# A change to a kernel

A Trainium2 kernel in raw Bass. Each change is traced through the code before it is run; then its result is given, and at the end why.

## The inputs

From the reference program:

~~~python
D_MODEL = 1024
BATCH = 1
SEQ = 512
DEPTH = 2
GRID_W = 64
CTX_LEN = 256
EPS = 1e-6
ATTN_Q_BLOCK = 128
NA_HEADS = 4
NA_HEAD_DIM = 64
NA_WIN_H = 8
NA_WIN_W = 16
NA_WIDTH = NA_HEADS * NA_HEAD_DIM
MLA_HEADS = 4
MLA_Q_RANK = 256
MLA_KV_RANK = 128
MLA_NOPE_DIM = 64
MLA_ROPE_DIM = 32
MLA_V_DIM = 64
MLA_WIDTH = MLA_HEADS * MLA_V_DIM
ROPE_THETA = 10000.0
GLA_HEADS = 4
GLA_DK = 64
GLA_DV = 128
GLA_KW = GLA_HEADS * GLA_DK
GLA_VW = GLA_HEADS * GLA_DV
GLA_GATE_RANK = 16
GLA_TAU = 16.0
GLA_CHUNK = 64
N_BRANCH = 3
N_EXPERTS = 16
EXPERT_FF = 1024
EC_CAPACITY = 2
IN_SIZES = (NA_WIDTH, NA_WIDTH, NA_WIDTH,
            MLA_Q_RANK, MLA_KV_RANK, MLA_ROPE_DIM,
            GLA_KW, GLA_KW, GLA_VW, GLA_GATE_RANK, GLA_GATE_RANK, GLA_VW,
            D_MODEL, D_MODEL, D_MODEL)
D_IN = sum(IN_SIZES)
kernel_name = 'hybrid_na_mla_gla_ec_diffusion_block'
_drawn_inputs = setup_inputs
def setup_inputs(seed: int = 0) -> dict:
    key = jax.random.key(seed)
    ks = iter(jax.random.split(key, 32))
    def nrm(shape, std):
        return jax.random.normal(next(ks), shape, jnp.float32) * std
    def gain(shape):
        return 1.0 + nrm(shape, 0.02)
    D = D_MODEL
    return {
        'x': nrm((BATCH, SEQ, D), 1.0),
        'c': nrm((BATCH, D), 1.0),
        'ctx': nrm((BATCH, CTX_LEN, D), 1.0),
        'c_ctx': nrm((D,), 1.0),
        'ada_w': nrm((DEPTH, D, 6 * D), 0.5 * D ** -0.5),
        'ada_b': nrm((DEPTH, 6 * D), 0.01),
        'norm1': gain((DEPTH, D)),
        'norm2': gain((DEPTH, D)),
        'w_in': nrm((DEPTH, D, D_IN), D ** -0.5),
        'na_rpb': nrm((DEPTH, NA_HEADS, 2 * NA_WIN_H - 1, 2 * NA_WIN_W - 1), 0.1),
        'mla_q_norm': gain((DEPTH, MLA_Q_RANK)),
        'mla_w_uq': nrm((DEPTH, MLA_Q_RANK, MLA_HEADS * (MLA_NOPE_DIM + MLA_ROPE_DIM)), MLA_Q_RANK ** -0.5),
        'mla_kv_norm': gain((DEPTH, MLA_KV_RANK)),
        'mla_w_ukv': nrm((DEPTH, MLA_KV_RANK, MLA_HEADS * (MLA_NOPE_DIM + MLA_V_DIM)), MLA_KV_RANK ** -0.5),
        'gla_w_af': nrm((DEPTH, GLA_GATE_RANK, GLA_KW), GLA_GATE_RANK ** -0.5),
        'gla_b_af': 1.0 + nrm((DEPTH, GLA_KW), 0.5),
        'gla_w_ab': nrm((DEPTH, GLA_GATE_RANK, GLA_KW), GLA_GATE_RANK ** -0.5),
        'gla_b_ab': 1.0 + nrm((DEPTH, GLA_KW), 0.5),
        'gla_o_norm': gain((DEPTH, GLA_DV)),
        'w_br_a': nrm((DEPTH, NA_WIDTH, D), NA_WIDTH ** -0.5),
        'w_br_b': nrm((DEPTH, MLA_WIDTH, D), MLA_WIDTH ** -0.5),
        'w_br_c': nrm((DEPTH, GLA_VW, D), GLA_VW ** -0.5),
        'w_out': nrm((DEPTH, D, D), D ** -0.5),
        'moe_router': nrm((DEPTH, D, N_EXPERTS), D ** -0.5),
        'moe_w_gate': nrm((DEPTH, N_EXPERTS, D, EXPERT_FF), D ** -0.5),
        'moe_w_up': nrm((DEPTH, N_EXPERTS, D, EXPERT_FF), D ** -0.5),
        'moe_w_down': nrm((DEPTH, N_EXPERTS, EXPERT_FF, D), EXPERT_FF ** -0.5),
        'final_norm': gain((D,)),
    }
def setup_inputs(seed=0):
    import zlib
    import numpy as np
    out = dict(_drawn_inputs(seed))
    spreads = {}
    factors = {'ada_b': 4.844,
     'norm1': 7.158,
     'norm2': 6.112,
     'na_rpb': 8.0,
     'mla_q_norm': 8.0,
     'mla_kv_norm': 8.0,
     'gla_o_norm': 8.0,
     'final_norm': 3.116}
    for name, (base, spread) in spreads.items():
        noise = np.random.default_rng([zlib.crc32(name.encode()), seed]).standard_normal(out[name].shape)
        drawn = base * np.exp(spread * noise) if base else spread * noise
        out[name] = __import__('jax').numpy.asarray(drawn.astype(out[name].dtype))
    for name, factor in factors.items():
        out[name] = (out[name] * factor).astype(out[name].dtype)
    return out
~~~

## The kernel

This version passes the check below. Parts that the changes do not touch are left out, as marked.

~~~python
from contextlib import ExitStack
import numpy as np
# ... lines 3 to 8 stand in the diff
P = 128
D = 1024
KD = D // P
SEQ, CTX = 512, 256
TOK = SEQ + CTX
NT = TOK // P
CT = CTX // P
# ... lines 16 to 24 left out
C = 64
NCH = TOK // C
RANK = 16
# ... lines 28 to 33 stand in the diff
O_NAQK, O_NAV, O_DQ, O_DKV = 0, 512, 768, 1024
O_GQK, O_GV, O_GA, O_OG, O_M = 1184, 1696, 2208, 2240, 2752
DMLA = QR + KVR + ROPE
K_ID, K_TRI, K_IOTA, K_WIN, K_COS, K_SIN, K_ONE = 0, 128, 384, 448, 512, 640, 768
K_ALL = 896
LAT, CX = slice(CTX, TOK), slice(0, CTX)
# ... lines 40 to 55 left out
        for half, pos in enumerate((tok // GRID_W, tok % GRID_W)):
# ... lines 57 to 63 left out
def hybrid_kernel(nc, a, out):
    ctx = ExitStack()
    with ctx:
        def sb(name, shape):
            return ctx.enter_context(nc.sbuf_tensor(name, shape, F32))
        def sem(name):
            return ctx.enter_context(nc.semaphore(name))
        def sems(name):
            return [sem(f"{name}{l}") for l in range(DEPTH)]
        KB = 256
        x_sb = sb("x_sb", [P, NT, D])
# ... lines 75 to 81 stand in the diff
        modT = sb("modT", [P, 48, 2])
        scl = sb("scl", [P, 2, KD, 2])
        router = sb("router", [P, KD, E])
        st = sb("st", [P, 64])
        stm = sb("stm", [P, 4, 8])
        mst = sb("mst", [P, 4, 12])
        top8 = sb("top8", [P, 2, 8])
        turn_s = sb("turn_s", [P, 2, NT, GE])
        hTf = hT[:, :, :].rearrange("p a b -> p (a b)")
        oTf = oT[:, :, :].rearrange("p a b -> p (a b)")
        ringf = ring[:, :, :].rearrange("p a b -> p (a b)")
        def carve(flat, kb, *dims):
            n = int(np.prod(dims))
            v = flat[:, int(kb * KB):int(kb * KB) + n]
            if len(dims) == 1:
                return v
            names = "abcd"[:len(dims)]
            return v.rearrange(f"p ({' '.join(names)}) -> p {' '.join(names)}",
                               **{c: d for c, d in zip(names, dims)})
        ar = arena[:, :]
        ident = cst[:, K_ID:K_ID + P]
# ... lines 103 to 105 left out
        ones = cst[:, K_ONE:K_ONE + P]
        xn1 = carve(ar, 0, NT, D)
        xn2 = carve(oTf, 0, NT, D)
# ... lines 109 to 141 left out
        qT, kT = carve(ar, 0, H, TOK), carve(ar, 32, H, TOK)
        mv = carve(ar, 12, NT, H, DH)
        prob = carve(ar, 78, 2, TOK)
        probT = carve(ar, 84, 2, NT, P)
        o_tok = carve(ar, 90, NT, 256)
        yT = carve(ar, 0, KD, TOK)
        w_br = carve(ar, 24, KD, D)
# ... lines 149 to 163 stand in the diff
        selT_l, selT_c = carve(ringf, 21, 2, SEQ), carve(ringf, 25, CTX)
        gate5 = carve(ringf, 26, D)
        aff = sb("aff", [P, NT, E])
        slot = sb("slot", [P, NT, E])
        fin_row = carve(ar, 0, D)
        fin = carve(ar, 4, SEQ // P, D)
        ps = [ctx.enter_context(nc.psum_tensor(f"ps{i}", [P, 512], F32)) for i in range(8)]
        rpb_scratch = [nc.dram_tensor(f"rpb_scratch{l}", [H * 15, PADW], F32, kind="Internal").ap()
# ... lines 172 to 244 left out
        m_up, m_sig, m_ok = sem("m_up"), sem("m_sig"), sem("m_ok")
        diag_ok, grow_up, grow_ok = sem("diag_ok"), sem("grow_up"), sem("grow_ok")
        y_up, y_ok = sem("y_up"), sem("y_ok")
# ... lines 248 to 259 stand in the diff
        started = sem("started")
        NJ = [sum(len(v) for v in projections(l).values()) for l in range(DEPTH)]
        NSEG = [len(segments(l)) for l in range(DEPTH)]
        NQ = [len(q_tiles(l)) for l in range(DEPTH)]
        UNITS = [H * n for n in NQ]
        NORMS = [n for l in range(DEPTH) for n in (NT, NQ[l])] + [SEQ // P]
# ... lines 266 to 272 left out
        def tile(t):
            return slice(t * P, (t + 1) * P)
# ... lines 275 to 284 left out
        def before(name, l):
            if name in ATTENTION:
                return sum(ATTENTION[name](i // 2) for i in range(l))
            return sum(COUNTS[name](i) if callable(COUNTS[name]) else COUNTS[name] for i in range(l))
        ATTENTION = {n: lambda l: UNITS[l] for n in ("s_up", "s_max", "s_exp", "p_up", "p_dve", "o_up", "o_ok")}
        ATTENTION |= {"p_act": lambda l: H * (NT - CT), "oT_up": lambda l: NQ[l], "oT_ok": lambda l: NQ[l]}
        TURNS = E // GE
        COUNTS = {
# ... lines 293 to 295 left out
            "z_up": 8, "z_act": 8, "z_dve": 8, "sp_ok": 4, "g_scan": 4, "g_exp": 8, "ke_ok": 4, "ke_up": 8, "ke_tok_ok": 8,
            "kv_up": 2 * KV_STEPS, "state_ok": 2 * KV_STEPS, "go_copied": lambda l: 2 * NQ[l],
            "mla_n": NT, "mlaT_up": lambda l: 2 * NSEG[l] + 2, "mlaT_ok": lambda l: 2 * NSEG[l] + 2,
# ... lines 299 to 306 stand in the diff
                                  "mla_root", "lg_up", "aff_exp", "aff_sh", "aff_ok", "affT_up", "top_ok", "slot_up",
                                  "slot_ok")}
        COUNTS |= {n: lambda l: UNITS[l] for n in ("a_up", "a_ok", "go_up")}
        COUNTS |= {n: lambda l: NQ[l] for n in ("go_ok", "goT_up", "goT_ok", "og_silu", "go_ms", "go_root")}
        COUNTS |= {n: lambda l: 24 * NSEG[l] for n in ("m_up", "m_sig", "m_ok")}
# ... lines 312 to 314 left out
        def _(sp):
            sp.dma_start(cst[:, :], a["constants"]).then_inc(cst_in, 16)
            sp.dma_start(x_sb[:, 0:CT, :], a["ctx"][0].rearrange("(t p) d -> p t d", p=P)).then_inc(x_in, 16)
            sp.dma_start(x_sb[:, CT:NT, :], a["x"][0].rearrange("(t p) d -> p t d", p=P)).then_inc(x_in, 16)
            def slot_read(l, i):
                kind, what = ring_loads(l)[i]
                if kind == "ada":
                    sp.wait_ge(ada_used, 12 * l + i + 1)
                elif kind == "m":
                    sp.wait_ge(m_up, before("m_up", l) + 3 * NSEG[l] * (what + 1))
# ... lines 325 to 340 stand in the diff
                    if i >= 2:
                        slot_read(l, i - 2)
                    if l and i == 0:
                        sp.wait_ge(x_ok, before("x_ok", l - 1) + moe_done(l - 1))
# ... lines 345 to 353 left out
                sp.wait_ge(y_ok, before("y_ok", l) + 2 * NQ[l])
                expert_loads(l, 0, True)
                with sp.Fori(1, TURNS) as g:
                    expert_loads(l, g, False)
            sp.wait_ge(fin_ok, SEQ // P)
            sp.dma_start(out[0].rearrange("(t p) d -> p t d", p=P), fin).then_inc(stored, 16)
            sp.wait_ge(stored, 16)
# ... lines 361 to 366 stand in the diff
                rows = ((R_AB, 48, a["ada_b"][l]), (R_N1, 8, a["norm1"][l]), (R_N2, 8, a["norm2"][l]), (R_C, 8, a["c"][0]),
                        (R_CC, 8, a["c_ctx"]), (R_QN, 2, a["mla_q_norm"][l]), (R_KVN, 1, a["mla_kv_norm"][l]),
                        (R_ON, 1, a["gla_o_norm"][l]), (R_BF, 2, a["gla_b_af"][l]), (R_BB, 2, a["gla_b_ab"][l]))
                for r, n, src in rows:
                    pool.dma_start(vecs[r:r + n, :], src.rearrange("(r c) -> r c", c=P)).then_inc(vec_in, 16)
# ... lines 372 to 380 left out
                for half in range(2):
                    for h in range(H):
                        src = bass.AP(rpb_scratch[l].tensor, (h * 15 + 1 - half) * PADW, [[1, 64], [PADW, 14], [1, 64]])
                        pool.dma_start(bias_raw[64 * half:64 * half + 64, h, :, :], src).then_inc(bias_in, 16)
# ... lines 385 to 393 left out
            pool.wait_ge(x_ok, before("x_ok", DEPTH - 1) + moe_done(DEPTH - 1))
            fn = a["final_norm"]
            pool.dma_start(fin_row, bass.AP(fn.tensor, fn.offset, [[0, P], [1, D]])).then_inc(fin_in, 16)
        @block.tensor
        def _(pe):
            mm, tr = nc.tensor.matmul, nc.tensor.transpose
# ... lines 400 to 403 left out
            def project(l, name):
                w = ring_entry(l, name, WIDTH[name])
                jobs = projections(l)[name]
                for i, (c0, width, kind, where, _, _) in enumerate(jobs):
# ... lines 408 to 410 left out
                    for k in range(KD):
                        if kind == "F":
                            size = where.stop - where.start
# ... lines 414 to 474 left out
            def chunk_states(l):
                pe.wait_ge(ke_tok_ok, before("ke_tok_ok", l) + 8)
                pe.wait_ge(z_dve, before("z_dve", l) + 8)
                for i in range(KV_STEPS):
                    for d in range(2):
                        c = order(d)[i]
                        t, r = c // 2, C * (c % 2)
                        bank = ps[4 + 2 * d + i % 2]
# ... lines 483 to 589 left out
            def latent_heads(l):
# ... lines 591 to 603 left out
                def up(t):
# ... lines 605 to 629 left out
            def merge(l):
                pe.wait_ge(wbr_in, before("wbr_in", l) + 48)
                q = 0
                for j in range(KD):
                    w = ring_entry(l, "m", 3 * P, j)
                    for seg in segments(l):
                        size = seg.stop - seg.start
                        for b, kts in enumerate(((0, 1), (2, 3), (4, 5, 6, 7))):
                            if q >= 4:
                                pe.wait_ge(m_ok, before("m_ok", l) + q - 3)
# ... lines 640 to 646 left out
                pe.wait_ge(m_ok, before("m_ok", l) + q)
                for n in range(4 * NSEG[l]):
# ... lines 649 to 651 left out
                    mm(ps[n % 2][:, :], ones, diag.rearrange("p a b -> p (a b)"), start=True, stop=True).then_inc(grow_up, 1)
                pe.wait_ge(wout_in, before("wout_in", l) + 16)
                q = 0
                for t in q_tiles(l):
                    for half in range(2):
                        if q >= 4:
                            pe.wait_ge(y_ok, before("y_ok", l) + q - 3)
# ... lines 659 to 663 left out
                pe.wait_ge(y_ok, before("y_ok", l) + q)
                pe.wait_ge(grow_ok, before("grow_ok", l) + 4 * NSEG[l])
            def route(l):
# ... lines 667 to 669 left out
                last.then_inc(lg_up, 1)
                pe.wait_ge(aff_ok, before("aff_ok", l) + 1)
                for t in q_tiles(l):
                    bank, at = (ps[1], t - CT) if t >= CT else (ps[2], t)
                    last = tr(bank[0:E, tile(at)], aff[:, t, :], ident)
                last.then_inc(affT_up, 1)
                pe.wait_ge(top_ok, before("top_ok", l) + 1)
                for t in q_tiles(l):
                    last = tr(ps[3][:, t * E:(t + 1) * E], slotT[0:E, tile(t)], ident[0:E, 0:E])
# ... lines 679 to 698 stand in the diff
                        for t in range(4):
                            last = tr(ps[6 + p][:, tile(t)], selw_l[:, t, 2 * p:2 * p + 2, :].rearrange("p a b -> p (a b)"), ident)
                        last.then_inc(selT_up, 1)
                    if has_ctx:
# ... lines 703 to 742 stand in the diff
                        for half in range(2):
                            if q >= 4:
                                pe.wait_ge(x_ok, before("x_ok", l) + g * nq + (q - 3))
                            cols = slice(512 * half, 512 * half + 512)
# ... lines 747 to 751 left out
                            last.then_inc(sc_up, 1)
# ... lines 753 to 775 left out
        def _(act):
            do = nc.scalar.activation
            own = [0]
            def link(ins):
                own[0] += 1
                ins.then_inc(act_own, 1)
                act.wait_ge(act_own, own[0])
            def copies(l, name):
                for i, (_, width, kind, where, dst, scale) in enumerate(projections(l)[name]):
                    n = first_job(l, name) + i
                    if n % 2 == 0:
                        act.wait_ge(proj_up, before("proj_up", l) + n + 1)
                        m, size = (width, where.stop - where.start) if kind == "F" else (P, width)
                        do(dst, ps[n % 4][0:m, 0:size], ACT.Copy, scale=scale).then_inc(proj_act, 1)
# ... lines 790 to 802 left out
            def attention(l, i):
# ... lines 804 to 806 left out
                def exps(u):
# ... lines 808 to 813 left out
                    if t >= CT:
                        src = s_bias[:, u % 2, :] if i == 0 else ps[2 * (u % 2)][:, :]
# ... lines 816 to 830 left out
            for l in range(DEPTH):
# ... lines 832 to 893 left out
                for f in range(3):
                    for seg in ((LAT, CX) if f == 2 else segments(l)):
                        act.wait_ge(mlaT_up, before("mlaT_up", l) + n + 1)
                        dst = dkvnT[:, seg] if f == 2 else dqnT[:, f, seg]
                        do(dst, ps[n % 4][:, 0:seg.stop - seg.start], ACT.Copy, scale=col(R_QN + f)).then_inc(mlaT_ok, 1)
                        n += 1
                q0 = q_tiles(l)[0]
                for t in range(NT):
# ... lines 902 to 910 left out
                    do(mv[:, t, :, :], kv[:, :, DH:128], ACT.Copy).then_inc(q_nope, 1)
# ... lines 912 to 917 left out
                for j in range(KD):
                    for seg in segments(l):
                        size = seg.stop - seg.start
                        for b in range(3):
                            act.wait_ge(m_up, before("m_up", l) + q + 1)
                            if q >= 2:
                                act.wait_ge(m_ok, before("m_ok", l) + q - 1)
                            do(sig[q % 2][:, 0:size], ps[2 * (q % 4)][:, 0:size], ACT.Sigmoid).then_inc(m_sig, 1)
                            q += 1
                n = 0
                for i in range(2):
                    for s in range(NSEG[l]):
                        for half in range(2):
                            act.wait_ge(grow_up, before("grow_up", l) + n + 1)
                            cols = slice(512 * half, 512 * half + 512)
                            if i == 0:
                                do(gate_row[:, s, cols], ps[n % 2][:, :], ACT.Copy).then_inc(grow_ok, 1)
                            else:
                                r = slice(0, CAPL) if s == 0 else slice(CAPL, CAPL + CAPC)
                                do(gate5[r, cols], ps[n % 2][r, :], ACT.Copy).then_inc(grow_ok, 1)
                            n += 1
                act.wait_ge(y_ok, before("y_ok", l) + 2 * NQ[l])
                squares(2 * l + 1, xn2)
                modulate(l, 1)
# ... lines 942 to 979 stand in the diff
        def _(dve):
            v = nc.vector
            own = [0]
            def link(ins):
                own[0] += 1
                ins.then_inc(dve_own, 1)
                dve.wait_ge(dve_own, own[0])
            def copies(l, name):
                for i, (_, width, kind, where, dst, scale) in enumerate(projections(l)[name]):
                    n = first_job(l, name) + i
                    if n % 2:
                        dve.wait_ge(proj_up, before("proj_up", l) + n + 1)
                        m, size = (width, where.stop - where.start) if kind == "F" else (P, width)
                        v.tensor_scalar(dst, ps[n % 4][0:m, 0:size], scale, None, ALU.mult).then_inc(proj_dve, 1)
            def root(s):
                t0 = NT - NORMS[s]
                dve.wait_ge(nrm_ss, sum(NORMS[:s + 1]))
                v.tensor_scalar(st[:, 8 + t0:8 + NT], st[:, t0:NT], 1.0 / D, EPS, ALU.mult, ALU.add).then_inc(nrm_ms, 1)
# ... lines 998 to 1000 left out
            def scaled(s, xn):
                for t in range(root(s), NT):
                    v.tensor_scalar(xn[:, t, :], x_sb[:, t, :], st[:, 24 + t:25 + t], None, ALU.mult).then_inc(xn_ok, 1)
            def modulate(l, i):
                s = 2 * l + i
                if CTX_NORMS[s]:
                    for k in range(KD):
                        dve.wait_ge(hc_up, KD * sum(CTX_NORMS[:s]) + k + 1)
                        v.tensor_scalar(hT[:, k, CX], ps[4 + k % 2][:, 0:CTX], scl[:, i, k, 1:2], modT[:, 24 * i + k, 1:2],
                                        ALU.mult, ALU.add).then_inc(h_ctx, 1)
# ... lines 1011 to 1065 left out
            for l in range(DEPTH):
# ... lines 1067 to 1113 left out
                for i in range(KV_STEPS):
                    for d in range(2):
                        c, nxt = order(d)[i], order(d)[i + 1]
# ... lines 1117 to 1158 left out
                v.tensor_scalar(mst[:, 1, 6:12], mst[:, 0, 6:12], 1.0 / QR, EPS, ALU.mult, ALU.add).then_inc(mla_ms, 1)
# ... lines 1160 to 1197 left out
                for j in range(KD):
                    for seg in segments(l):
                        size = seg.stop - seg.start
                        for b in range(3):
                            dve.wait_ge(m_sig, before("m_sig", l) + q + 1)
                            br = ps[2 * (q % 4) + 1][:, 0:size]
# ... lines 1204 to 1211 stand in the diff
                dve.wait_ge(m_ok, before("m_ok", l) + q)
                n = 0
                for i in range(2):
                    for s in range(NSEG[l]):
                        for half in range(2):
# ... lines 1217 to 1219 left out
                            v.tensor_tensor(diag, ident.unsqueeze(1).to_broadcast([P, 4, P]),
                                            modT[:, m0:m0 + 4, s:s + 1].to_broadcast([P, 4, P]), ALU.mult).then_inc(diag_ok, 1)
# ... lines 1222 to 1224 left out
                for t in q_tiles(l):
                    for half in range(2):
                        cols = slice(512 * half, 512 * half + 512)
# ... lines 1228 to 1235 stand in the diff
                modulate(l, 1)
                dve.wait_ge(lg_up, before("lg_up", l) + 1)
                nt = NT - q0
                lg = ps[0][:, q0 * E:NT * E].rearrange("p (t e) -> p t e", e=E)
                link(v.tensor_reduce(st[:, 48 + q0:48 + NT], lg, AX_X, ALU.max))
                v.tensor_tensor(aff[:, q0:NT, :], lg, st[:, 48 + q0:48 + NT].unsqueeze(2).to_broadcast([P, nt, E]), ALU.subtract
# ... lines 1242 to 1245 left out
                v.tensor_tensor(aff[:, q0:NT, :], aff[:, q0:NT, :], st[:, 56 + q0:56 + NT].unsqueeze(2).to_broadcast([P, nt, E]),
                                ALU.mult).then_inc(aff_ok, 1)
# ... lines 1248 to 1256 left out
                cols = slice(q0 * P, TOK)
                link(v.tensor_scalar(chosen[0:E, cols], work[0:E, cols], 0.0, None, ALU.is_lt))
                for seg in segs:
                    last = v.tensor_tensor_scan(slotT[0:E, seg], ones[0:E, 0:1].to_broadcast([E, seg.stop - seg.start]),
                                                chosen[0:E, seg], 0.0, ALU.mult, ALU.add)
                link(last)
                link(v.tensor_tensor(slotT[0:E, cols], slotT[0:E, cols], chosen[0:E, cols], ALU.mult))
                v.tensor_scalar(slotT[0:E, cols], slotT[0:E, cols], 1.0, None, ALU.subtract).then_inc(top_ok, 1)
                dve.wait_ge(slot_up, before("slot_up", l) + 1)
# ... lines 1266 to 1274 stand in the diff
                    for t in range(q0, NT):
                        dst, i, cap = (sel_l, t - CT, CAPL) if t >= CT else (sel_c, t, CAPC)
                        last = v.tensor_tensor(dst[:, i, :, :], iota[:, 0:cap].unsqueeze(1).to_broadcast([P, GE, cap]),
                                               turn_s[:, 0, t, :].unsqueeze(2).to_broadcast([P, GE, cap]), ALU.is_equal)
                    last.then_inc(turn_own, 1)
                    dve.wait_ge(turn_own, before("turn_own", l) + g * 3 + 3)
                    for t in range(q0, NT):
                        src, dst, i, cap = (sel_l, selw_l, t - CT, CAPL) if t >= CT else (sel_c, selw_c, t, CAPC)
# ... lines 1283 to 1322 stand in the diff
                            cols = slice(512 * half, 512 * half + 512)
                            dve.wait_ge(sc_up, before("sc_up", l) + g * nq + (q + 1))
                            v.tensor_tensor(x_sb[:, t, cols], x_sb[:, t, cols], ps[q % 4][:, :], ALU.add).then_inc(x_ok, 1)
# ... lines 1326 to 1346 left out
~~~

## The check

Each version is built for the chip and then run in the instruction-level simulator with its race detector on. The run must end, and the outputs must be finite and agree with the reference within bounds. A version can fail by a data race, a semaphore race, a deadlock, NaN or inf, wrong values, a read of memory that it has not written, or a refusal by the build. The simulator fills memory that was never written with NaN and refuses most reads of bytes that still belong to an earlier tile. The race detector takes semaphore waits and drains, with what follows from them, as order. Queue order serves between TensorE's matmuls and transposes, except in the row-tile case below; on another engine it does not order a compute instruction's write after an earlier compute instruction's read, whatever the distance. It also counts as data races, when nothing orders them, two engines on one PSUM bank and 32-partition quadrant, reads included; two matmuls from different row tiles of one tiling mode into one bank and quadrant; and two Pool instructions in which different Q7 cores both read or both write the same 16 partitions, the cores being counted from each operand's start partition. A wait on an engine's compute instruction covers its earlier compute instructions. Most reads of SBUF or PSUM bytes last written under another tensor's name are refused, padding included.

## Change 1, to the kernel above

~~~diff
--- before.py
+++ after.py
@@ -3,6 +3,7 @@
 import concourse.bass as bass
 from concourse import mybir
 F32 = mybir.dt.float32
+F32R = mybir.dt.float32r
 ALU = mybir.AluOpType
 ACT = mybir.ActivationFunctionType
 AX_X = mybir.AxisListType.X
@@ -28,6 +29,20 @@
 E = 16
 CAPL, CAPC = 2 * SEQ // E, 2 * CTX // E
 GE = 4
+ROWS = CAPL + CAPC
+GRAIN = 4
+SLOTS = 3
+def turn_loads():
+    gate_up = [[(j, m, half, part) for half in range(2) for m in ("gate", "up") for part in range(2)] for j in range(GE)]
+    down = [[(j, "down", half, part) for half in range(2) for part in range(2)] for j in range(GE)]
+    out = list(gate_up[0])
+    for j in range(GE):
+        out += (gate_up[j + 1] if j + 1 < GE else []) + down[j]
+    return out
+LOADS = turn_loads()
+PER_TURN = len(LOADS)
+def used(j, matrix, half):
+    return SLOTS + LOADS.index((j, matrix, half, 1)) + 1
 NEG = -1.0e30
 WIN = 31
 PADW = 2 * GRID_W - 1
@@ -75,7 +90,14 @@
         hT = sb("hT", [P, KD, TOK])
         oT = sb("oT", [P, KD, TOK])
         ring = sb("ring", [P, 2, 16 * KB])
-        arena = sb("arena", [P, 96 * KB])
+        with nc.sbuf_tensor("arena", [P, 96 * KB], F32) as arena:
+            pass
+        def sbr(name, shape):
+            return ctx.enter_context(nc.sbuf_tensor(name, shape, F32R))
+        w_hi, w_lo = sbr("w_hi", [P, SLOTS, GRAIN, 512]), sbr("w_lo", [P, SLOTS, GRAIN, 512])
+        xg_hi, xg_lo = sbr("xg_hi", [P, KD, GE, ROWS]), sbr("xg_lo", [P, KD, GE, ROWS])
+        hidT_hi, hidT_lo = sbr("hidT_hi", [P, KD, ROWS]), sbr("hidT_lo", [P, KD, ROWS])
+        rest = sb("rest", [P, 18 * KB])
         cst = sb("cst", [P, K_ALL])
         vT = sb("vT", [P, R_ALL])
         silc = sb("silc", [P, 2, KD])
@@ -149,15 +171,14 @@
         w_out = carve(ar, 56, KD, D)
         gate_row = carve(ar, 88, 2, D)
         sig = [carve(ringf, 12, SEQ), carve(ringf, 14, SEQ)]
-        part = carve(ringf, 30, SEQ)
+        branch = carve(ringf, 30, SEQ)
         diag = carve(ringf, 30, 4, P)
-        ex = [carve(ar, 16 * i, KD, 512) for i in range(6)]
+        w_in_slot = [carve(ar, 78, GRAIN, 512), carve(ar, 86, GRAIN, 512), carve(hTf, 16, GRAIN, 512)]
         affT, work = carve(hTf, 0, TOK), carve(hTf, 3, TOK)
         chosen, slotT = carve(hTf, 6, TOK), carve(hTf, 9, TOK)
-        xg = carve(hTf, 0, KD, GE, CAPL + CAPC)
-        ye_l, ye_c = carve(hTf, 12, 2, D), carve(hTf, 20, D)
+        ye_l, ye_c = carve(hTf, 0, 2, D), carve(hTf, 8, D)
+        xg_sum = carve(hTf, 12, 2, GE * ROWS)
         hid = carve(ringf, 0, D)
-        hidT = carve(ringf, 4, KD, CAPL + CAPC)
         g_act = carve(ringf, 7, 2, 512)
         sel_l, selw_l = carve(ringf, 11, 4, GE, CAPL), carve(ringf, 15, 4, GE, CAPL)
         sel_c, selw_c = carve(ringf, 19, CT, GE, CAPC), carve(ringf, 20, CT, GE, CAPC)
@@ -248,12 +269,14 @@
         lg_up, aff_exp, aff_sh, aff_ok, affT_up, top_ok, slot_up, slot_ok = (
             sem("lg_up"), sem("aff_exp"), sem("aff_sh"), sem("aff_ok"), sem("affT_up"), sem("top_ok"),
             sem("slot_up"), sem("slot_ok"))
-        ex_in = [sem(f"ex_in{i}") for i in range(6)]
+        ex_in = [sem(f"ex_in{i}") for i in range(SLOTS)]
+        w_hi_ok, w_lo_ok, w_used = sem("w_hi_ok"), sem("w_lo_ok"), sem("w_used")
         sel_ok, selT_up, selT_ok = sem("sel_ok"), sem("selT_up"), sem("selT_ok")
-        xg_up, xg_act, xg_dve = sem("xg_up"), sem("xg_act"), sem("xg_dve")
-        gu_up, gu_silu, hid_ok = sem("gu_up"), sem("gu_silu"), sem("hid_ok")
+        xg_up, xg_sum_ok, xg_hi_ok, xg_lo_ok = sem("xg_up"), sem("xg_sum_ok"), sem("xg_hi_ok"), sem("xg_lo_ok")
+        xg_zero = sem("xg_zero")
+        gu_silu, hid_ok = sem("gu_silu"), sem("hid_ok")
         hidT_up, hidT_act, hidT_dve = sem("hidT_up"), sem("hidT_act"), sem("hidT_dve")
-        ye_up, ye_ok, sc_up, x_ok = sem("ye_up"), sem("ye_ok"), sem("sc_up"), sem("x_ok")
+        ye_ok, sc_up, x_ok = sem("ye_ok"), sem("sc_up"), sem("x_ok")
         fin_in, fin_ok, stored = sem("fin_in"), sem("fin_ok"), sem("stored")
         dve_own, act_own = sem("dve_own"), sem("act_own")
         turn_own = sem("turn_own")
@@ -299,8 +322,9 @@
             "qk_up": NT, "q_nope": NT, "qk_tok": NT, "qkT_up": NT, "qkT_act": lambda l: NQ[l], "qkT_dve": NT,
             "y_up": lambda l: 2 * NQ[l], "y_ok": lambda l: 2 * NQ[l],
             "sel_ok": TURNS, "selT_up": lambda l: TURNS * (1 + NSEG[l]), "selT_ok": lambda l: TURNS * (1 + NSEG[l]),
-            "xg_up": 8 * TURNS, "xg_act": 4 * TURNS, "xg_dve": 4 * TURNS, "gu_up": 4 * E, "gu_silu": 2 * E, "hid_ok": 2 * E,
-            "hidT_up": 2 * E, "hidT_act": E, "hidT_dve": E, "ye_up": 2 * E, "ye_ok": 2 * E, "turn_own": 3 * TURNS,
+            "xg_up": KD * TURNS, "xg_sum_ok": KD * TURNS, "xg_hi_ok": KD * TURNS, "xg_lo_ok": KD * TURNS,
+            "w_hi_ok": PER_TURN * TURNS, "w_lo_ok": PER_TURN * TURNS, "w_used": PER_TURN * TURNS,
+            "gu_silu": 2 * E, "hid_ok": 2 * E, "hidT_up": 2 * E, "hidT_act": 2 * E, "hidT_dve": 2 * E, "ye_ok": 2 * E, "turn_own": 3 * TURNS,
             "sc_up": lambda l: 2 * TURNS * NQ[l], "x_ok": lambda l: 2 * TURNS * NQ[l],
         }
         COUNTS |= {n: 1 for n in ("rpb_padded", "vecs_up", "vecs_ok", "silu_ok", "mod_ok", "mla_ss", "mla_ms",
@@ -325,16 +349,13 @@
                 else:
                     sp.wait_ge(proj_up, before("proj_up", l) + last_job(l, kind))
             def expert_loads(l, g, first):
-                for j in range(GE):
-                    for i, (name, half) in enumerate((("moe_w_gate", 0), ("moe_w_up", 0), ("moe_w_gate", 1),
-                                                      ("moe_w_up", 1), ("moe_w_down", 0), ("moe_w_down", 1))):
-                        if not first or j:
-                            if i < 4:
-                                sp.wait_ge(gu_up, g * (4 * GE) + (before("gu_up", l) + 4 * (j - 1) + i + 1))
-                            else:
-                                sp.wait_ge(ye_up, g * (2 * GE) + (before("ye_up", l) + 2 * (j - 1) + i - 3))
-                        src = a[name][l, bass.ds(g * GE + j, 1), :, 512 * half:512 * half + 512]
-                        sp.dma_start(ex[i], src.rearrange("e (k p) n -> p (e k) n", p=P)).then_inc(ex_in[i], 16)
+                for i, (j, matrix, half, part) in enumerate(LOADS):
+                    if not first or i >= SLOTS:
+                        sp.wait_ge(w_lo_ok, before("w_lo_ok", l) + g * PER_TURN + (i - SLOTS + 1))
+                    elif i == 2:
+                        sp.wait_ge(lg_up, l + 1)
+                    src = a["moe_w_" + matrix][l, bass.ds(g * GE + j, 1), part * 512:part * 512 + 512, 512 * half:512 * half + 512]
+                    sp.dma_start(w_in_slot[i % SLOTS], src.rearrange("e (k p) n -> p (e k) n", p=P)).then_inc(ex_in[i % SLOTS], 16)
             for l in range(DEPTH):
                 for i, (kind, what) in enumerate(ring_loads(l)):
                     n = l * RL + i
@@ -361,6 +382,7 @@
         @block.gpsimd
         def _(pool):
             nc.gpsimd.memset(mst[:, :, :], 1.0).then_inc(started, 1)
+            nc.gpsimd.memset(turn_s[:, :, :, :], 0.0).then_inc(w_used, SLOTS)
             for l in range(DEPTH):
                 if l:
                     pool.wait_ge(x_ok, before("x_ok", l - 1) + moe_done(l - 1))
@@ -679,20 +701,28 @@
                 last.then_inc(slot_up, 1)
             def experts(l):
                 has_ctx = NSEG[l] - 1
-                rows = CAPL + CAPC * has_ctx
                 ns = 2 + has_ctx
                 nq = 2 * NQ[l]
-                with pe.Fori(0, E // GE) as g:
+                def product(g, i, bank, x_hi, x_lo, k0, part):
+                    pe.wait_ge(w_lo_ok, before("w_lo_ok", l) + g * PER_TURN + (i + 1))
+                    for k in range(GRAIN):
+                        for n, (x, w) in enumerate(((x_hi, w_hi), (x_lo, w_hi), (x_hi, w_lo))):
+                            last = mm(bank[0:ROWS, :], x(k0 + k), w[:, i % SLOTS, k, :], start=part == 0 and k == 0 and n == 0,
+                                      stop=part == 1 and k == GRAIN - 1 and n == 2)
+                    last.then_inc(w_used, 1)
+                if not has_ctx:
+                    pe.wait_ge(xg_zero, 2)
+                with pe.Fori(0, TURNS) as g:
                     pe.wait_ge(sel_ok, before("sel_ok", l) + g + 1)
                     for dt in range(KD):
                         if dt >= 2:
-                            pe.wait_ge((xg_act, xg_dve)[dt % 2], before("xg_act", l) + g * 4 + ((dt - 2) // 2 + 1))
+                            pe.wait_ge(xg_sum_ok, before("xg_sum_ok", l) + g * KD + (dt - 1))
                         bank = ps[4 + dt % 2]
                         for t in range(4):
                             last = mm(bank[:, 0:GE * CAPL], xn2[:, CT + t, tile(dt)], sel_l[:, t, :, :].rearrange("p a b -> p (a b)"),
                                       start=t == 0, stop=t == 3)
                         for t in range(CT * has_ctx):
-                            last = mm(bank[:, GE * CAPL:GE * (CAPL + CAPC)], xn2[:, t, tile(dt)],
+                            last = mm(bank[:, GE * CAPL:GE * ROWS], xn2[:, t, tile(dt)],
                                       sel_c[:, t, :, :].rearrange("p a b -> p (a b)"), start=t == 0, stop=t == CT - 1)
                         last.then_inc(xg_up, 1)
                     for p in range(2):
@@ -703,40 +733,27 @@
                         for t in range(CT):
                             last = tr(ps[0][:, tile(t)], selw_c[:, t, :, :].rearrange("p a b -> p (a b)"), ident)
                         last.then_inc(selT_up, 1)
-                    pe.wait_ge(xg_act, before("xg_act", l) + g * 4 + 4)
-                    pe.wait_ge(xg_dve, before("xg_dve", l) + g * 4 + 4)
+                    pe.wait_ge(xg_lo_ok, before("xg_lo_ok", l) + g * KD + KD)
                     pe.wait_ge(selT_ok, before("selT_ok", l) + g * ns + ns)
-                    def gate_up(j):
-                        for half in range(2):
+                    for i, (j, matrix, half, part) in enumerate(LOADS):
+                        if matrix != "down":
+                            if j and matrix == "gate" and part == 0:
+                                pe.wait_ge(hid_ok, before("hid_ok", l) + g * 8 + (2 * (j - 1) + half + 1))
+                            product(g, i, ps[2 * half + (matrix == "up")], lambda k: xg_hi[:, k, j, :], lambda k: xg_lo[:, k, j, :],
+                                    GRAIN * part, part)
+                            continue
+                        if half == 0 and part == 0:
+                            pe.wait_ge(hid_ok, before("hid_ok", l) + g * 8 + (2 * j + 2))
                             if j:
-                                pe.wait_ge(hid_ok, before("hid_ok", l) + g * 8 + (2 * (j - 1) + half + 1))
-                            for which in range(2):
-                                i = 2 * half + which
-                                pe.wait_ge(ex_in[i], g * (16 * GE) + 16 * (l * E + j + 1))
-                                for k in range(KD):
-                                    last = mm(ps[i][0:rows, :], xg[:, k, j, 0:rows], ex[i][:, k, :], start=k == 0, stop=k == KD - 1)
-                                last.then_inc(gu_up, 1)
-                    gate_up(0)
-                    for j in range(GE):
-                        if j + 1 < GE:
-                            gate_up(j + 1)
-                        pe.wait_ge(hid_ok, before("hid_ok", l) + g * 8 + (2 * j + 2))
-                        pe.nop(nofuse=True)
-                        for part_i in range(2):
-                            for k in range(4):
-                                last = tr(ps[4 + part_i][:, k * rows:(k + 1) * rows], hid[0:rows, tile(4 * part_i + k)],
-                                          ident[0:rows, 0:rows])
-                            last.then_inc(hidT_up, 1)
-                        pe.wait_ge(hidT_act, before("hidT_act", l) + g * 4 + (j + 1))
-                        pe.wait_ge(hidT_dve, before("hidT_dve", l) + g * 4 + (j + 1))
-                        for half in range(2):
-                            if j:
-                                pe.wait_ge(ye_ok, before("ye_ok", l) + g * 8 + (2 * (j - 1) + half + 1))
-                            pe.wait_ge(ex_in[4 + half], g * (16 * GE) + 16 * (l * E + j + 1))
-                            for k in range(KD):
-                                last = mm(ps[6 + half][0:rows, :], hidT[:, k, 0:rows], ex[4 + half][:, k, :],
-                                          start=k == 0, stop=k == KD - 1)
-                            last.then_inc(ye_up, 1)
+                                pe.wait_ge(hidT_dve, before("hidT_dve", l) + g * 8 + 2 * j)
+                            for b in range(2):
+                                for k in range(4):
+                                    last = tr(ps[4 + b][:, k * ROWS:(k + 1) * ROWS], hid[0:ROWS, tile(4 * b + k)], ident[0:ROWS, 0:ROWS])
+                                last.then_inc(hidT_up, 1)
+                            pe.wait_ge(hidT_dve, before("hidT_dve", l) + g * 8 + (2 * j + 2))
+                        if j and part == 0:
+                            pe.wait_ge(ye_ok, before("ye_ok", l) + g * 8 + (2 * (j - 1) + half + 1))
+                        product(g, i, ps[6 + half], lambda k: hidT_hi[:, k, :], lambda k: hidT_lo[:, k, :], GRAIN * part, part)
                     pe.wait_ge(ye_ok, before("ye_ok", l) + g * 8 + 8)
                     q = 0
                     for t in q_tiles(l):
@@ -942,38 +959,57 @@
                 act.wait_ge(aff_sh, before("aff_sh", l) + 1)
                 do(aff[:, q0:NT, :], aff[:, q0:NT, :], ACT.Exp).then_inc(aff_exp, 1)
                 has_ctx = NSEG[l] - 1
-                rows = CAPL + CAPC * has_ctx
                 ns = 2 + has_ctx
-                with act.Fori(0, E // GE) as g:
-                    for dt in range(0, KD, 2):
+                with act.Fori(0, TURNS) as g:
+                    def high(i):
+                        act.wait_ge(ex_in[i % SLOTS], 16 * TURNS * PER_TURN // SLOTS * l + g * (16 * PER_TURN // SLOTS)
+                                    + 16 * (i // SLOTS + 1))
+                        act.wait_ge(w_used, before("w_used", l) + g * PER_TURN + (i + 1))
+                        do(w_hi[:, i % SLOTS, :, :], w_in_slot[i % SLOTS], ACT.Copy).then_inc(w_hi_ok, 1)
+                    def silu(j, half):
+                        act.wait_ge(w_used, before("w_used", l) + g * PER_TURN + used(j, "gate", half))
+                        if j:
+                            act.wait_ge(hid_ok, before("hid_ok", l) + g * 8 + (2 * (j - 1) + half + 1))
+                        do(g_act[0:ROWS, half, :], ps[2 * half][0:ROWS, :], ACT.Silu).then_inc(gu_silu, 1)
+                    def hidden_high(j):
+                        if j:
+                            act.wait_ge(w_used, before("w_used", l) + g * PER_TURN + used(j - 1, "down", 1))
+                        for b in range(2):
+                            act.wait_ge(hidT_up, before("hidT_up", l) + g * 8 + (2 * j + b + 1))
+                            do(hidT_hi[:, 4 * b:4 * b + 4, :], ps[4 + b][:, 0:4 * ROWS].rearrange("p (a b) -> p a b", a=4), ACT.Copy
+                               ).then_inc(hidT_act, 1)
+                    for i in range(SLOTS):
+                        high(i)
+                    for dt in range(KD):
                         act.wait_ge(xg_up, before("xg_up", l) + g * KD + (dt + 1))
+                        if dt >= 2:
+                            act.wait_ge(xg_lo_ok, before("xg_lo_ok", l) + g * KD + (dt - 1))
                         for s in range(1 + has_ctx):
-                            c = slice(0, CAPL) if s == 0 else slice(CAPL, rows)
-                            b = slice(GE * c.start, GE * c.stop)
-                            last = do(xg[:, dt, :, c], ps[4][:, b].rearrange("p (a b) -> p a b", a=GE), ACT.Identity,
+                            c, n = ((0, CAPL), (CAPL, CAPC))[s]
+                            last = do(xg_sum[:, dt % 2, GE * c:GE * (c + n)], ps[4 + dt % 2][:, GE * c:GE * (c + n)], ACT.Identity,
                                       scale=scl[:, 1, dt, s:s + 1], bias=modT[:, 24 + dt, s:s + 1])
-                        last.then_inc(xg_act, 1)
+                        last.then_inc(xg_sum_ok, 1)
+                        act.wait_ge(xg_sum_ok, before("xg_sum_ok", l) + g * KD + (dt + 1))
+                        for s in range(1 + has_ctx):
+                            c, n = ((0, CAPL), (CAPL, CAPC))[s]
+                            last = do(xg_hi[:, dt, :, c:c + n], xg_sum[:, dt % 2, GE * c:GE * (c + n)].rearrange("p (a b) -> p a b", a=GE),
+                                      ACT.Copy)
+                        last.then_inc(xg_hi_ok, 1)
                     for p in range(2):
                         act.wait_ge(selT_up, before("selT_up", l) + g * ns + (p + 1))
                         do(selT_l[:, p, :], ps[6 + p][:, :], ACT.Copy).then_inc(selT_ok, 1)
                     if has_ctx:
                         act.wait_ge(selT_up, before("selT_up", l) + g * ns + 3)
                         do(selT_c, ps[0][:, 0:CTX], ACT.Copy).then_inc(selT_ok, 1)
-                    def silu(j):
-                        for half in range(2):
-                            act.wait_ge(gu_up, before("gu_up", l) + g * 16 + (4 * j + 2 * half + 1))
-                            if j:
-                                act.wait_ge(hid_ok, before("hid_ok", l) + g * 8 + (2 * (j - 1) + half + 1))
-                            do(g_act[0:rows, half, :], ps[2 * half][0:rows, :], ACT.Silu).then_inc(gu_silu, 1)
-                    silu(0)
-                    for j in range(GE):
-                        if j + 1 < GE:
-                            silu(j + 1)
-                        act.wait_ge(hidT_up, before("hidT_up", l) + g * 8 + (2 * j + 1))
-                        if j:
-                            act.wait_ge(ye_up, before("ye_up", l) + g * 8 + 2 * j)
-                        do(hidT[:, 0:4, 0:rows], ps[4][:, 0:4 * rows].rearrange("p (a b) -> p a b", a=4), ACT.Copy
-                           ).then_inc(hidT_act, 1)
+                    for i in range(SLOTS, PER_TURN + SLOTS):
+                        j, matrix, half, part = LOADS[i - SLOTS]
+                        if part == 1 and matrix == "gate":
+                            silu(j, half)
+                        if i < PER_TURN:
+                            high(i)
+                        nxt = LOADS[i - SLOTS + 1] if i - SLOTS + 1 < PER_TURN else None
+                        if nxt and nxt[1:] == ("down", 0, 0):
+                            hidden_high(nxt[0])
             act.wait_ge(x_ok, before("x_ok", DEPTH - 1) + moe_done(DEPTH - 1))
             squares(2 * DEPTH, fin)
         @block.vector
@@ -1204,8 +1240,8 @@
                             if b == 0:
                                 v.tensor_tensor(yT[:, j, seg], sig[q % 2][:, 0:size], br, ALU.mult).then_inc(m_ok, 1)
                             else:
-                                link(v.tensor_tensor(part[:, 0:size], sig[q % 2][:, 0:size], br, ALU.mult))
-                                v.tensor_tensor(yT[:, j, seg], yT[:, j, seg], part[:, 0:size], ALU.add).then_inc(m_ok, 1)
+                                link(v.tensor_tensor(branch[:, 0:size], sig[q % 2][:, 0:size], br, ALU.mult))
+                                v.tensor_tensor(yT[:, j, seg], yT[:, j, seg], branch[:, 0:size], ALU.add).then_inc(m_ok, 1)
                                 if b == 1:
                                     dve.wait_ge(m_ok, before("m_ok", l) + q + 1)
                             q += 1
@@ -1228,8 +1264,8 @@
                         dve.wait_ge(y_up, before("y_up", l) + q + 1)
                         if q:
                             dve.wait_ge(y_ok, before("y_ok", l) + q)
-                        link(v.tensor_tensor(part, ps[2 + q % 4][:, :], gate_row[:, 0 if t >= CT else 1, cols], ALU.mult))
-                        v.tensor_tensor(x_sb[:, t, cols], x_sb[:, t, cols], part, ALU.add).then_inc(y_ok, 1)
+                        link(v.tensor_tensor(branch, ps[2 + q % 4][:, :], gate_row[:, 0 if t >= CT else 1, cols], ALU.mult))
+                        v.tensor_tensor(x_sb[:, t, cols], x_sb[:, t, cols], branch, ALU.add).then_inc(y_ok, 1)
                         q += 1
                 dve.wait_ge(y_ok, before("y_ok", l) + q)
                 scaled(2 * l + 1, xn2)
@@ -1266,9 +1302,40 @@
                 v.tensor_copy(slot[:, q0:NT, :], ps[3][:, q0 * E:NT * E].rearrange("p (t e) -> p t e", e=E)).then_inc(slot_ok, 1)
                 dve.wait_ge(slot_ok, before("slot_ok", l) + 1)
                 has_ctx = NSEG[l] - 1
-                rows = CAPL + CAPC * has_ctx
                 nq = 2 * NQ[l]
-                with dve.Fori(0, E // GE) as g:
+                if not has_ctx:
+                    for buf in (xg_hi, xg_lo):
+                        v.tensor_scalar(buf[:, :, :, CAPL:ROWS].rearrange("p a b c -> p (a b) c"),
+                                        ones[:, 0:CAPC].unsqueeze(1).to_broadcast([P, KD * GE, CAPC]), 0.0, None, ALU.mult
+                                        ).then_inc(xg_zero, 1)
+                with dve.Fori(0, TURNS) as g:
+                    def low(i):
+                        dve.wait_ge(w_hi_ok, before("w_hi_ok", l) + g * PER_TURN + (i + 1))
+                        dve.wait_ge(w_used, before("w_used", l) + g * PER_TURN + (i + 1))
+                        v.tensor_tensor(w_lo[:, i % SLOTS, :, :], w_in_slot[i % SLOTS], w_hi[:, i % SLOTS, :, :].bitcast(F32),
+                                        ALU.subtract).then_inc(w_lo_ok, 1)
+                    def hidden(j, half):
+                        dve.wait_ge(w_used, before("w_used", l) + g * PER_TURN + used(j, "up", half))
+                        dve.wait_ge(gu_silu, before("gu_silu", l) + g * 8 + (2 * j + half + 1))
+                        if j:
+                            dve.wait_ge(hidT_up, before("hidT_up", l) + g * 8 + 2 * j)
+                        v.tensor_tensor(hid[0:ROWS, 512 * half:512 * half + 512], g_act[0:ROWS, half, :],
+                                        ps[2 * half + 1][0:ROWS, :], ALU.mult).then_inc(hid_ok, 1)
+                    def hidden_low(j):
+                        if j:
+                            dve.wait_ge(w_used, before("w_used", l) + g * PER_TURN + used(j - 1, "down", 1))
+                        for b in range(2):
+                            dve.wait_ge(hidT_act, before("hidT_act", l) + g * 8 + (2 * j + b + 1))
+                            v.tensor_tensor(hidT_lo[:, 4 * b:4 * b + 4, :], ps[4 + b][:, 0:4 * ROWS].rearrange("p (a b) -> p a b", a=4),
+                                            hidT_hi[:, 4 * b:4 * b + 4, :].bitcast(F32), ALU.subtract).then_inc(hidT_dve, 1)
+                    def results(j, half):
+                        cols = slice(512 * half, 512 * half + 512)
+                        dve.wait_ge(w_used, before("w_used", l) + g * PER_TURN + used(j, "down", half))
+                        r = 64 * (j % 2)
+                        last = v.tensor_tensor(ye_l[r:r + 64, j // 2, cols], ps[6 + half][0:64, :], gate5[0:64, cols], ALU.mult)
+                        if has_ctx:
+                            last = v.tensor_tensor(ye_c[32 * j:32 * j + 32, cols], ps[6 + half][64:96, :], gate5[64:96, cols], ALU.mult)
+                        last.then_inc(ye_ok, 1)
                     v.tensor_copy(turn_s[:, 0, q0:NT, :], slot[:, q0:NT, bass.ds(g * GE, GE)]).then_inc(turn_own, 1)
                     v.tensor_copy(turn_s[:, 1, q0:NT, :], aff[:, q0:NT, bass.ds(g * GE, GE)]).then_inc(turn_own, 1)
                     dve.wait_ge(turn_own, before("turn_own", l) + g * 3 + 2)
@@ -1283,40 +1350,27 @@
                         last = v.tensor_tensor(dst[:, i, :, :], src[:, i, :, :],
                                                turn_s[:, 1, t, :].unsqueeze(2).to_broadcast([P, GE, cap]), ALU.mult)
                     last.then_inc(sel_ok, 1)
-                    for dt in range(1, KD, 2):
-                        dve.wait_ge(xg_up, before("xg_up", l) + g * KD + (dt + 1))
+                    for i in range(SLOTS):
+                        low(i)
+                    for dt in range(KD):
+                        dve.wait_ge(xg_hi_ok, before("xg_hi_ok", l) + g * KD + (dt + 1))
                         for s in range(1 + has_ctx):
-                            c = slice(0, CAPL) if s == 0 else slice(CAPL, rows)
-                            b = slice(GE * c.start, GE * c.stop)
-                            last = v.tensor_scalar(xg[:, dt, :, c], ps[5][:, b].rearrange("p (a b) -> p a b", a=GE),
-                                                   scl[:, 1, dt, s:s + 1], modT[:, 24 + dt, s:s + 1], ALU.mult, ALU.add)
-                        last.then_inc(xg_dve, 1)
-                    def hidden(j):
-                        for half in range(2):
-                            dve.wait_ge(gu_up, before("gu_up", l) + g * 16 + (4 * j + 2 * half + 2))
-                            dve.wait_ge(gu_silu, before("gu_silu", l) + g * 8 + (2 * j + half + 1))
-                            if j:
-                                dve.wait_ge(hidT_up, before("hidT_up", l) + g * 8 + 2 * j)
-                            v.tensor_tensor(hid[0:rows, 512 * half:512 * half + 512], g_act[0:rows, half, :],
-                                            ps[2 * half + 1][0:rows, :], ALU.mult).then_inc(hid_ok, 1)
-                    hidden(0)
-                    for j in range(GE):
-                        dve.wait_ge(hidT_up, before("hidT_up", l) + g * 8 + (2 * j + 2))
-                        if j:
-                            dve.wait_ge(ye_up, before("ye_up", l) + g * 8 + 2 * j)
-                        v.tensor_copy(hidT[:, 4:8, 0:rows], ps[5][:, 0:4 * rows].rearrange("p (a b) -> p a b", a=4)
-                                      ).then_inc(hidT_dve, 1)
-                        if j + 1 < GE:
-                            hidden(j + 1)
-                        for half in range(2):
-                            cols = slice(512 * half, 512 * half + 512)
-                            dve.wait_ge(ye_up, before("ye_up", l) + g * 8 + (2 * j + half + 1))
-                            r = 64 * (j % 2)
-                            last = v.tensor_tensor(ye_l[r:r + 64, j // 2, cols], ps[6 + half][0:64, :], gate5[0:64, cols], ALU.mult)
-                            if has_ctx:
-                                last = v.tensor_tensor(ye_c[32 * j:32 * j + 32, cols], ps[6 + half][64:96, :], gate5[64:96, cols],
-                                                       ALU.mult)
-                            last.then_inc(ye_ok, 1)
+                            c, n = ((0, CAPL), (CAPL, CAPC))[s]
+                            last = v.tensor_tensor(xg_lo[:, dt, :, c:c + n],
+                                                   xg_sum[:, dt % 2, GE * c:GE * (c + n)].rearrange("p (a b) -> p a b", a=GE),
+                                                   xg_hi[:, dt, :, c:c + n].bitcast(F32), ALU.subtract)
+                        last.then_inc(xg_lo_ok, 1)
+                    for i in range(SLOTS, PER_TURN + SLOTS):
+                        j, matrix, half, part = LOADS[i - SLOTS]
+                        if part == 1 and matrix == "up":
+                            hidden(j, half)
+                        if part == 1 and matrix == "down":
+                            results(j, half)
+                        if i < PER_TURN:
+                            low(i)
+                        nxt = LOADS[i - SLOTS + 1] if i - SLOTS + 1 < PER_TURN else None
+                        if nxt and nxt[1:] == ("down", 0, 0):
+                            hidden_low(nxt[0])
                     q = 0
                     for t in q_tiles(l):
                         for half in range(2):
~~~

### Trace

1. The diff, hunk by hunk.
   - Adds `F32R`.
   - Adds `ROWS`=96, `GRAIN`=4, `SLOTS`=3, `LOADS`, `PER_TURN` and `used`.
   - `arena` is allocated and closed at once; `w_hi`, `w_lo`, `xg_hi`, `xg_lo`, `hidT_hi`, `hidT_lo` and `rest` go over the same bytes.
   - `part` is renamed `branch`; `w_in_slot`, `ye_l`, `ye_c` and `xg_sum` are new or moved views.
   - The semaphores `w_hi_ok`, `w_lo_ok`, `w_used`, `xg_*_ok` and `xg_zero` come in; `gu_up` and `ye_up` go. Counts follow.
   - SP loads 48 pieces per turn through three slots.
   - Pool adds a memset of `turn_s` that increments `w_used` by 3.
   - PE walks `LOADS` with three products per k.
   - ACT makes the high parts, silu and the copies of hidT; DVE makes the low parts, hid, the low hidT and the results.

2. Space under `arena`. `w_hi` is 3·4·512 = 6144 floats, 24 KiB, and `w_lo` the same, so they end at 48. `xg_hi` and `xg_lo` are 8·4·96 floats, 12 KiB each, ending at 72. `hidT_hi` and `hidT_lo` are 3 KiB each, ending at 78. `rest` is 18, ending at 96. The sum equals the old arena, and `w_in_slot` at 78 and 86 ends at 94, inside `rest`. The third slot, `carve(hTf, 16, ...)`, is 16 to 24 KiB, the end of hT. These fit.

3. Do the new views clobber live bytes? In hTf, `ye_l` has 0–8, `ye_c` 8–12, `xg_sum` 12–15 and slot two 16–24. The router's last read of hT is signalled by `lg_up`, and SP's load 2 waits `sp.wait_ge(lg_up, l + 1)`. Loads 0 and 1 go to 78–94, over w_out and gate_row, after the wait for all of `y_ok`. The `ye` writes over affT and slotT come after a PE product that itself follows `sel_ok`. Nothing live is overwritten here.

4. Loads and slots. The order of `LOADS` is gate_up[0] at 0–7, gate_up[1] at 8–15, down[0] at 16–19, gate_up[2] at 20–27, down[1] at 28–31, gate_up[3] at 32–39, down[2] at 40–43, down[3] at 44–47. `PER_TURN` is 48 and each slot gets 16 loads a turn. For g=1, i=0 SP waits w_lo_ok ≥ 48−3+1 = 46, which is low(45), the last reader of slot 0. ACT's `ex_in` wait gives 16 for i=0, 32 for i=3, and 256 more per turn. The counts match.

5. `w_used` starts at 3 from Pool. high(3) waits for ≥ 4, so product(0) must be done; high(i) in general needs product(i−3). Could PE's increments stand in for Pool's? Product(0) needs low(0), which waits `w_used` ≥ 1, and only Pool can supply that. So Pool's increment comes first.

6. Is Pool's `memset(turn_s...)` ordered before DVE's copy into `turn_s`? That copy comes ahead of DVE's first `w_used` wait. `started` covers only the earlier memset. Order could come through Pool's later work, whose lines are partly left out. Not settled on the printed lines.

7. `xg_sum`. ACT at dt=2 waits xg_lo_ok ≥ 1, so DVE's read of dt=0 is finished. At the next turn's dt=0 it waits `xg_up`, behind which PE waited `xg_lo_ok` + 8. In the layer without context, rows 64 to 95 of both xg buffers are zeroed and PE waits `xg_zero` ≥ 2, so all 96 rows are written.

8. Now the DVE tail loop, g=0, l=0. `for i in range(SLOTS, PER_TURN + SLOTS)` looks at LOADS[i−3], does `hidden` or `results`, and only then `low(i)`.
   - i=3: LOADS[0], gate; low(3).
   - i=6: LOADS[3] = (0, up, 0, 1); hidden(0,0) waits w_used ≥ 3+3+1 = 7 and gu_silu ≥ 1. With j=0 there is no hidT wait. Then low(6).
   - i=10: LOADS[7]; hidden(0,1), then low(10).
   - i=11, 12, 13: LOADS[8..10], no consumer; low(11), low(12), low(13).
   - i=14: LOADS[11] = (1, up, 0, 1); hidden(1,0), before low(14).

9. What does hidden(1,0) wait for? w_used ≥ 15, met by product(11); gu_silu ≥ 3, from ACT; and, as j=1, `dve.wait_ge(hidT_up, before("hidT_up", l) + g * 8 + 2 * j)`, which is hidT_up ≥ 2. The only increments of `hidT_up` are PE's `last.then_inc(hidT_up, 1)` in the branch for `half == 0 and part == 0` of a down load. The first is at LOADS[16] = (0, down, 0, 0).

10. Can PE get to index 16? Before it come products 12, 13, 14 and 15 in program order. Product(12) needs w_lo_ok ≥ 13 and product(13) ≥ 14; low(12) and low(13) were issued at i=12 and 13, and their waits w_used ≥ 13 and ≥ 14 are met by products 9 and 10. Product(14) opens with `pe.wait_ge(w_lo_ok, ... + (i + 1))`, so ≥ 15. That is low(14).

11. low(14) stands on DVE behind hidden(1,0). So DVE waits for hidT_up = 2, PE waits for w_lo_ok = 15, and each signal lies past the other's wait. Is there another source? `w_lo_ok` is incremented only in `low`, and `hidT_up` only in that PE branch. PE's earlier wait hid_ok ≥ 1 at LOADS[8] and ≥ 2 at LOADS[12] is met by hidden(0,0) and hidden(0,1), so PE does get as far as product(14). The circle closes.

12. Does ACT alter this? At i=12 it runs silu(1,0), waiting w_used ≥ 13 and hid_ok ≥ 1, both met. It goes on to high(14) and beyond until `w_used` stops. SP waits behind `w_lo_ok`. Neither increments what is missing. The removed code ran `hidden(j + 1)` with all of gate_up(j+1) free to run on PE, since its weights came by DMA with no DVE step; here each weight piece passes through DVE.

13. Remaining places. The `results` writes wait `w_used` for down part 1, and PE's banks 6 and 7 wait `ye_ok`; hidden_high and hidden_low wait for the earlier down product. The float32r operands of the matmuls are written as `F32R` by ACT and DVE. On whether the builder takes an increment of 3 on a Pool memset, the Trainium skill speaks of compute increments of 1 but states no refusal.

14. Weighing. The `turn_s` order and the increment of 3 are possible faults that unseen lines may settle. The cycle between DVE's hidden(1,0) and PE's product(14) arises in the first turn of the first layer on every schedule. The forecast is a deadlock.

Verdict before the run: it deadlocks (chance of passing: 3 in 100).

### Result

The version failed with a data race.

~~~text
RaceCondition: Single-core race (core 0)
WRITE(turn_s) without proper synchronization with prior op WRITE(turn_s) which is Pool instruction #6, but this WRITE is only synchronized with Pool instructions through #5.
Prior Instruction I-940 :  PL Memset out=[dt.float32@turn_s_set:[[48, 128], [1, 48]]] mode=Const constant=0  update:S[w_used]+=3
Current Instruction I-12044 : DVE TensorCopy out=[dt.float32@turn_s_set:[[48, 128], [1, 24]]] in=[dt.float32@slot_set:R[DVE_tmp_12049][[96, 128], [16, 6], [1, 4]]]  update:S[turn_own]++1
~~~

## Trying a fix

Step 6 left this open: Pool instruction #6, I-940, is `memset(turn_s...)`, and DVE's I-12044 knows Pool only through #5. DVE needs a `w_used` wait ahead of `turn_s`; there it keeps Pool's increment. Steps 8 to 11 found a deadlock behind it: `hidden(1, 0)` must follow `low(14)`.

~~~diff
--- before.py
+++ after.py
@@ -1309,4 +1309,5 @@
                                         ones[:, 0:CAPC].unsqueeze(1).to_broadcast([P, KD * GE, CAPC]), 0.0, None, ALU.mult
                                         ).then_inc(xg_zero, 1)
+                dve.wait_ge(w_used, SLOTS)
                 with dve.Fori(0, TURNS) as g:
                     def low(i):
@@ -1363,5 +1364,5 @@
                     for i in range(SLOTS, PER_TURN + SLOTS):
                         j, matrix, half, part = LOADS[i - SLOTS]
-                        if part == 1 and matrix == "up":
+                        if part == 1 and matrix == "up" and j == 0:
                             hidden(j, half)
                         if part == 1 and matrix == "down":
@@ -1372,4 +1373,7 @@
                         if nxt and nxt[1:] == ("down", 0, 0):
                             hidden_low(nxt[0])
+                            if nxt[0] + 1 < GE:
+                                for b in range(2):
+                                    hidden(nxt[0] + 1, b)
                     q = 0
                     for t in q_tiles(l):
~~~

The wait for 3 counts Pool's memset, and every PE increment follows that memset through `low(0)`. For later experts both `hidden` halves now follow `hidden_low` of the expert before, at i=18, 30 and 42. By then `low` has run past the loads PE needs to reach its transposes, and each later `hid_ok` wait is met. Counts and space are unchanged. The risk is a further fault in the untested expert loop, so a pass is likely but not certain. Chance of passing: 82 in 100.

The patched version passed the check.

The passing run confirms the added `w_used` wait against the race, though not on a chip; it tested no hunk alone, so the deadlock and its move of `hidden` were not shown apart. Both are cures. For later experts the patch gives up the place of the second `hidden` half ahead of `hidden_low` of the expert before; the first half's place there was the deadlock itself. Besides `low(14)`, `low(15)` must also come before `hidden(1,0)`, since PE reaches index 16 through product(15).

## Why change 1 failed

The deciding rule, from the check's own terms, is that waits and drains, with what follows from them, order two engines; issuing an instruction early does not. Before the change no printed Pool line wrote `turn_s`, so DVE's copy needed no wait on Pool. The second fault, traced but not run alone, has its own rule: an engine runs its program in order, so a wait must not depend on an instruction that stands behind it.

On a chip the Trainium skill's architecture page calls unsynced access to the same memory a real hazard. A late memset would zero the slot numbers. It is issued at the kernel's start, thousands of instruction ids before the copy, so whether it ever lands late is not settled; not run.

The trace in hindsight. Step 6 asked the right question, then left it open on the guess that Pool's later work might give order. The printed Pool lines after the memset are waits on `x_ok` and DMA starts; their completion semaphores count the DMAs' data, and no printed line makes one wait for the memset. Step 14 then ranked the cycle first without placing the two in DVE's program: the `turn_s` copy stands at the head of the turn, before `low(0)`, and so before `hidden(1,0)`.

Steps 8 to 11 recount correctly, but the race stopped the check before that cycle could show. In the patched version `hidden(1,0)` comes at i=18, after `low(14)` and `low(15)`, and PE's transposes at index 16 need `hid_ok` 2, which `hidden(0,1)` gives at i=10.

To carry over. When an added instruction serves to preset a semaphore, treat its output as a real write: find the accesses to those bytes on other engines and require that waits or drains, with what follows from them, order each with that write. A wait on that semaphore that counts the increment, or on the increment of a later compute instruction of the same engine, is one way. With two faults, place both in the program of the engine that meets them before ranking.
